# A change to a kernel

A Trainium2 kernel in Tile for eight cores. Each change is traced through the code before it is run; then its result is given, and at the end why.

## The inputs

From the reference program:

~~~python
D_MODEL = 2048
BATCH = 1
SEQ = 512
DEPTH = 1
PLE_DIM = 256
A_HEADS = 16
A_KV_GROUPS = 4
A_REP = A_HEADS // A_KV_GROUPS
HEAD_DIM = 64
A_WIDTH = A_HEADS * HEAD_DIM
A_KV_WIDTH = A_KV_GROUPS * HEAD_DIM
CMP_LEN = 32
CMP_STRIDE = 16
CMP_RATIO = CMP_LEN // CMP_STRIDE
SEL_BLOCK = 64
SEL_TOP_N = 16
WINDOW = 512
Q_BLOCK = 128
FORCE_BONUS = 1000.0
B_WIDTH = D_MODEL // 2
B_GROUPS = 8
B_GROUP_DIM = B_WIDTH // B_GROUPS
B_CHUNK = 128
N_BRANCHES = 2
NEG = -1e30
EPS = 1e-6
IN_SPLITS = [A_WIDTH,
             6 * A_KV_WIDTH,
             3 * A_HEADS,
             A_WIDTH,
             2 * B_WIDTH,
             B_WIDTH,
             N_BRANCHES * D_MODEL]
IN_WIDTH = int(sum(IN_SPLITS))
SPLIT_IDX = [int(c) for c in np.cumsum(IN_SPLITS)[:-1]]
kernel_name = "hybrid_nsa_gmlp_gated_block"
_drawn_inputs = setup_float32
def setup_float32(seed: int = 0) -> dict:
    key = jax.random.key(0)
    ks = jax.random.split(key, 24)
    f32 = jnp.float32
    nrm = lambda k, shape, sc: jax.random.normal(k, shape, f32) * sc
    L = DEPTH
    return {
        "x": nrm(ks[0], (BATCH, SEQ, D_MODEL), 1.0),
        "p": nrm(ks[1], (DEPTH, BATCH, SEQ, PLE_DIM), 1.0),
        "norm_g": 1.0 + nrm(ks[2], (L, D_MODEL), 0.05),
        "w_in": nrm(ks[3], (L, D_MODEL, IN_WIDTH), D_MODEL ** -0.5),
        "cmp_pe_k": nrm(ks[4], (L, CMP_LEN, HEAD_DIM), 0.1),
        "cmp_w1_k": nrm(ks[5], (L, CMP_LEN, HEAD_DIM, HEAD_DIM), (CMP_LEN * HEAD_DIM) ** -0.5),
        "cmp_w2_k": nrm(ks[6], (L, HEAD_DIM, HEAD_DIM), HEAD_DIM ** -0.5),
        "cmp_pe_v": nrm(ks[7], (L, CMP_LEN, HEAD_DIM), 0.1),
        "cmp_w1_v": nrm(ks[8], (L, CMP_LEN, HEAD_DIM, HEAD_DIM), (CMP_LEN * HEAD_DIM) ** -0.5),
        "cmp_w2_v": nrm(ks[9], (L, HEAD_DIM, HEAD_DIM), HEAD_DIM ** -0.5),
        "ln_v_g": 1.0 + nrm(ks[10], (L, B_WIDTH), 0.05),
        "ln_v_b": nrm(ks[11], (L, B_WIDTH), 0.02),
        "sgu_w": nrm(ks[12], (L, B_GROUPS, B_CHUNK, B_CHUNK), B_CHUNK ** -0.5),
        "sgu_b": 1.0 + nrm(ks[13], (L, B_GROUPS, B_CHUNK), 0.05),
        "w_up_a": nrm(ks[14], (L, A_WIDTH, D_MODEL), A_WIDTH ** -0.5),
        "w_up_b": nrm(ks[15], (L, B_WIDTH, D_MODEL), B_WIDTH ** -0.5),
        "w_out": nrm(ks[16], (L, D_MODEL, D_MODEL), D_MODEL ** -0.5),
        "w_ple": nrm(ks[17], (L, PLE_DIM, D_MODEL), PLE_DIM ** -0.5),
        "w_ple_gate": nrm(ks[18], (L, D_MODEL, D_MODEL), D_MODEL ** -0.5),
        "final_g": 1.0 + nrm(ks[19], (D_MODEL,), 0.05),
    }
def setup_float32(seed=0):
    import zlib
    import numpy as np
    out = dict(_drawn_inputs(seed))
    spreads = {}
    factors = {'norm_g': 2.693,
     'cmp_pe_k': 8.0,
     'cmp_w1_k': 4.451,
     'cmp_w2_k': 4.421,
     'cmp_pe_v': 21.044,
     'ln_v_g': 8.0,
     'ln_v_b': 33.621,
     'sgu_b': 6.026}
    for name, (base, spread) in spreads.items():
        noise = np.random.default_rng([zlib.crc32(name.encode()), seed]).standard_normal(out[name].shape)
        drawn = base * np.exp(spread * noise) if base else spread * noise
        out[name] = __import__('jax').numpy.asarray(drawn.astype(out[name].dtype))
    for name, factor in factors.items():
        out[name] = (out[name] * factor).astype(out[name].dtype)
    return out
def setup_inputs():
    return {k: jnp.asarray(v).astype(jnp.bfloat16) for k, v in setup_float32(0).items()}
~~~

## The kernel

This version passes the check below. Parts that the changes do not touch are left out, as marked.

~~~python
import numpy as np
from concourse import mybir
import concourse.bass as bass
ALL = ("core_a", "core_b", "hbm")
BF = mybir.dt.bfloat16
F32 = mybir.dt.float32
A = mybir.AluOpType
AF = mybir.ActivationFunctionType
AX = mybir.AxisListType.X
NEG = -1e30
EPS = 1e-6
OQ, OKV, OG, OZA, OUV, OZB, OM = 0, 1024, 2560, 2608, 3632, 5680, 6704
# ... lines 13 to 27 left out
def kernel(tc, ins, outs):
    nc = tc.nc
    ds = bass.ds
    slopes = np.array([[2.0 ** (-(r + 0.5)), 2.0 ** (-(r + 1.0))] for r in range(8)], dtype=np.float32)
    slope_tab = nc.inline_tensor(slopes, name="slope_tab")
    w_in = ins["w_in"]
    def after(dma, inst):
        tc.add_manual_dep(dma.ins, inst.ins.name, mybir.DependencyInfo(mybir.DependencyClass.Sync, mybir.DependencyReason.DATA))
    with (
        tc.sbuf_pool(name="big", bufs=1) as P,
        tc.sbuf_pool(name="work", bufs=3) as W,
        tc.psum_pool(name="pacc", bufs=3) as PA,
        tc.psum_pool(name="ptr", bufs=2) as PT,
        tc.psum_pool(name="ps", bufs=2) as PS,
        tc.psum_pool(name="pv", bufs=1) as PV,
# ... lines 43 to 49 stand in the diff
        win3 = lambda off, n: w_in[0, :, ds(off, n)].rearrange("(c p) f -> p c f", p=128)
        gTb = P.tile([128, 2], BF, name="gTb")
        nc.scalar.dma_start(out=gTb[:], in_=ins["norm_g"][0, :].rearrange("(c p) -> p c", p=128))
        sl = P.tile([128, 2], F32, name="sl")
# ... lines 54 to 62 stand in the diff
        xTp = [P.tile([128, 8, 512], BF, name=f"xT{j}", tag=f"xT{j}") for j in range(2)]
        ssall = P.tile([128, 8, 4], F32, name="ssall")
        kvall = P.tile([128, 8, 512], BF, name="kvall", tag="g8a")
        call = P.tile([64, 8, 32], BF, name="call")
        stall = P.tile([128, 8, 24], F32, name="stall")
# ... lines 68 to 70 left out
        shared = [*xTp, ssall, kvall, call, stall, oball, *oaall, *mall]
        def gather(dst, src, pat="R p f -> S p R f"):
            cc, slot = cur
            s = next(slot)
            inc = cc.remote_dma_broadcast_einops(dst, src, remote_sem=s, repeat=pat)
            cc.wait_inc(s, inc, acquire=[dst])
        def xT(c):
            return xTp[c % 2][:, c // 2, :]
        CH = [0, 2, 4, 6, 8, 10, 12, 14, 1, 3, 5, 7, 9, 11, 13, 15]
        with tc.collective(replica_groups=[list(range(8))], shared_outs=[t[:] for t in shared], sems=len(shared) + 1) as cc:
            cur = (cc, iter(cc.sems))
# ... lines 82 to 112 stand in the diff
            pe = P.tile([32, 64], BF, name="pe")
            def wcmp(k, sx):
                for dst, nm, rr in ((w1, "cmp_w1_", "l d e -> d l e"), (pe, "cmp_pe_", None), (w2, "cmp_w2_", None)):
                    src = ins[nm + sx][0]
                    nc.sync.dma_start(out=dst[:], in_=src.rearrange(rr) if rr else src, cond=(kap == k))
            wcmp(0, "k")
            wq, _ = wload("wq", OQ + 128 * pid, 128)
            wu, _ = wload("wu", OUV + 128 * pid, 128)
            wcmp(1, "v")
            wv, _ = wload("wv", OUV + 1024 + 128 * pid, 128)
            xownT = P.tile([128, 2, 512], BF, name="xownT")
            nc.vector.tensor_copy(xownT[:].rearrange("p n t -> p (n t)"), tx[:])
            pid_v = nc.vector.partition_id()
# ... lines 126 to 129 left out
            D = W.tile([128, 512], F32, name="D", tag="f2", bufs=4)
# ... lines 131 to 135 left out
            nc.gpsimd.affine_select(out=rowv[:], in_=rowv[:], pattern=[[128, 4]], compare_op=A.is_ge, fill=0.0, base=-31, channel_multiplier=1)
            T = P.tile([128, 2, 512], F32, name="T")
            Tc = P.tile([128, 4, 2, 32], F32, name="Tc")
            def bias_tables(h):
                nc.gpsimd.tensor_scalar(T[:, h, :], D[:], sl[:, h:h + 1], None, A.mult)
# ... lines 141 to 154 stand in the diff
            r = P.tile([128, 4], F32, name="r")
            nc.gpsimd.tensor_tensor(r[:], ms[:], nhalf[:], A.pow)
            bias_tables(0)
# ... lines 158 to 160 left out
            nc.vector.tensor_copy(rh[:], r[:])
            nc.vector.tensor_copy(rhl[:, 0, :], rh[:])
            nc.vector.tensor_sub(rhl[:, 1, :], r[:], rhl[:, 0, :])
# ... lines 164 to 170 stand in the diff
                nc.tensor.matmul(pR[:], lhsT=ones[:], rhs=dgf[:, a * 512:(a + 1) * 512], start=(a == 0), stop=(a == 1))
            R = P.tile([128, 512], F32, name="R")
            nc.vector.tensor_copy(R[:], pR[:])
            def gate_evac(acc, name):
                z = W.tile([128, 512], F32, name="mz", tag="f2", bufs=4)
                nc.vector.tensor_mul(z[:], acc[:], R[:])
# ... lines 177 to 183 stand in the diff
                nc.tensor.matmul(kvA[:], lhsT=wkv[:, c, 0:128], rhs=xT(c), start=(c == 0), stop=(c == 15))
            for c in CH:
                nc.tensor.matmul(kvB[0:112, :], lhsT=wkv[:, c, 128:240], rhs=xT(c), start=(c == 0), stop=(c == 15))
            kvp = P.tile([128, 512], BF, name="kvp")
            cp = P.tile([64, 32], BF, name="cp")
            cT = W.tile([128, 512], F32, name="cT", tag="f2", bufs=4)
            gl = P.tile([128, 512], BF, name="gl")
            nc.vector.tensor_mul(kvp[64:128, :], kvA[64:128, :], R[64:128, :])
            nc.vector.tensor_mul(cT[0:64, :], kvA[0:64, :], R[0:64, :])
# ... lines 193 to 199 stand in the diff
            nc.sync.dma_start(out=lng[:], in_=ins["ln_v_g"][0:1, :].to_broadcast([128, 128]))
            nc.sync.dma_start(out=lnb[:], in_=ins["ln_v_b"][0:1, :].to_broadcast([128, 128]))
            sgw = P.tile([128, 128], BF, name="sgw")
# ... lines 203 to 220 stand in the diff
                nc.tensor.transpose(pp[:, 64 + i * 48:64 + (i + 1) * 48], gl[64:112, i * 128:(i + 1) * 128], ident[64:112, 64:112])
            peT = P.tile([64, 32], F32, name="peT")
# ... lines 223 to 233 stand in the diff
                    kc[:, hh, :, :], cT[0:64, :].rearrange("p (n l) -> p n l", l=16),
                    peT[:, 16 * hh:16 * hh + 16].unsqueeze(1).to_broadcast([64, 32, 16]), A.add)
# ... lines 236 to 375 stand in the diff
                for h in range(2):
                    if b == 0 and h == 0:
                        sbs[qb] = (W.tile([128, 4], F32, name="mx"), [])
                    mx, lst = sbs[qb]
                    qq = qd if h == b else qc
                    s = PS.tile([128, 512], F32, name="s")
                    nc.tensor.matmul(s[:, 0:nk], lhsT=qq[64 * b:64 * b + 64, qb * 128:(qb + 1) * 128],
                                     rhs=kx[64 * b:64 * b + 64, 0:nk], start=True, stop=True)
                    sb = W.tile([128, 512], F32, name="sb", bufs=4)
                    a = b * 2 + h
                    nc.vector.tensor_tensor_reduce(sb[:, 0:nk], s[:, 0:nk], T[:, h, (3 - qb) * 128:512], 1.0, 3e38,
                                                   A.add, A.min, mx[:, a:a + 1])
                    lst.append(sb)
            def exps(qb):
                nk = (qb + 1) * 128
                mx, lst = sbs[qb]
                prs = []
# ... lines 393 to 399 left out
                tps = PT.tile([128, 1024], BF, name="tp")
# ... lines 401 to 411 left out
            def pvmm(qb, b, prT, pvp):
                for h in range(2):
                    for kb in range(qb + 1):
                        o = (h * (qb + 1) + kb) * 128
                        nc.tensor.matmul(pvp[:, 1 + b, h, :], lhsT=prT[:, o:o + 128], rhs=vn[:, kb, 64 * b:64 * b + 64],
                                         start=(kb == 0), stop=(kb == qb))
            oaT = P.tile([128, 512], BF, name="oaT")
            def combine(qb, pvp):
# ... lines 420 to 426 stand in the diff
            def outp(qb, tm):
                po = PS.tile([128, 512], F32, name="s")
                tmf = tm[:].rearrange("p b h f -> p b (h f)")
# ... lines 430 to 436 stand in the diff
            sums = P.tile([128, 4, 3, 2], F32, name="sums")
            pcT = P.tile([32, 8, 128], BF, name="pcT")
            def cmp_attn2():
                nc.vector.reduce_sum(sums[:, :, 0, :], pcx[:].rearrange("p (i h) n -> p i h n", h=2), AX)
                ptc = PT.tile([128, 1024], BF, name="tp")
# ... lines 442 to 449 stand in the diff
                    nc.tensor.matmul(pvps[qb][:, 0, h, :], lhsT=pcT[:, qb * 2 + h, :], rhs=vc[:], start=True, stop=True)
# ... lines 451 to 495 stand in the diff
                    acc = PA.tile([128, 2, 256], F32, name="acc")
                    for c in range(8):
                        nc.tensor.matmul(acc[:, 1, :], lhsT=wupb[:, c, n * 128:(n + 1) * 128], rhs=oball[:, c, hf * 256:(hf + 1) * 256], start=(c == 0), stop=(c == 7))
                    for c in range(8):
                        nc.tensor.matmul(acc[:, 0, :], lhsT=wupa[:, c, n * 128:(n + 1) * 128], rhs=oaall[hf][:, c, :], start=(c == 0), stop=(c == 7))
                    m1 = W.tile([128, 256], F32, name="m1", tag="f1", bufs=6)
                    m2 = W.tile([128, 256], F32, name="m2", tag="f1", bufs=6)
                    nc.vector.scalar_tensor_tensor(m1[:], tmb[n][:, hf * 256:(hf + 1) * 256], 1.0, acc[:, 1, :], A.add, A.mult)
                    nc.vector.scalar_tensor_tensor(m2[:], tma[n][:, hf * 256:(hf + 1) * 256], 1.0, acc[:, 0, :], A.add, A.mult)
                    nc.vector.tensor_add(mT[hf][:, n, :], m1[:], m2[:])
                gather(mall[hf][:], mT[hf][:].rearrange("p n t -> p (n t)"))
            pT = P.tile([128, 2, 512], BF, name="pT")
            tpp = PT.tile([128, 1024], BF, name="tp")
            for c in range(2):
                for i in range(4):
                    nc.tensor.transpose(tpp[:, c * 512 + i * 128:c * 512 + (i + 1) * 128], pt[:, i, c * 128:(c + 1) * 128], ident[:])
            nc.scalar.activation(pT[:].rearrange("p c t -> p (c t)"), tpp[:], AF.Copy, scale=0.5)
        x2all = [P.tile([128, 8, 512], BF, name=f"x2all{h}", tag="g8" + "ab"[h]) for h in range(2)]
        fin = [P.tile([128, 2, 8, 256], BF, name=f"fin{j}", tag=f"xT{j}") for j in range(2)]
        finS = P.tile([128, 4, 9], F32, name="finS")
        nc.vector.memset(finS[:, :, 8:9], 2048 * EPS)
        with tc.collective(replica_groups=[list(range(8))], shared_outs=[x2all[0][:], x2all[1][:], fin[0][:], fin[1][:], finS[:, :, 0:8]], sems=10) as cc:
            cur = (cc, iter(cc.sems))
            x2T = [P.tile([128, 2, 256], BF, name=f"x2T{h}") for h in range(2)]
            for hf in range(2):
                ma = mall[hf][:].rearrange("p r (n t) -> p (r n) t", n=2)
                for n in range(2):
                    acc = PA.tile([128, 512], F32, name="acc")
                    for c in range(16):
                        nc.tensor.matmul(acc[:, 0:256], lhsT=wog[:, c, n * 128:(n + 1) * 128], rhs=ma[:, c, :], start=(c == 0), stop=(c == 15))
                    nc.vector.tensor_add(x2T[hf][:, n, :], acc[:, 0:256], xownT[:, n, hf * 256:(hf + 1) * 256])
                gather(x2all[hf][:], x2T[hf][:].rearrange("p n t -> p (n t)"))
            def finish(i):
                last = i == 3
                tot = W.tile([128, 1], F32, name="tot")
                nc.vector.reduce_sum(tot[:], finS[:, i, :], AX)
                fr = W.tile([128, 1], F32, name="fr")
                nc.gpsimd.tensor_tensor(fr[:], tot[:], nhalf[:, 0:1], A.pow)
                ot = P.tile([128, 8, 256], BF, name="ot", tag="w4", bufs=5)
                orow = outs[0][0, i * 128:(i + 1) * 128, :]
                fi = fin[i // 2][:, i % 2, :, :]
                if last:
                    nc.scalar.activation(ot[:, 0:4, :], fi[:, 0:4, :], AF.Copy, scale=fr[:, 0:1])
                    nc.vector.tensor_scalar(ot[:, 4:8, :], fi[:, 4:8, :], fr[:, 0:1], None, A.mult)
                    nc.sync.dma_start(out=orow[:, 1024:2048], in_=ot[:, 4:8, :].rearrange("p r f -> p (r f)"))
                    nc.scalar.dma_start(out=orow[:, 0:1024], in_=ot[:, 0:4, :].rearrange("p r f -> p (r f)"))
                else:
                    nc.vector.tensor_scalar(ot[:], fi, fr[:, 0:1], None, A.mult)
                    nc.sync.dma_start(out=orow, in_=ot[:].rearrange("p r f -> p (r f)"))
            fgs = P.tile([128, 256], F32, name="fgs")
            nc.vector.tensor_scalar(fgs[:], fg[:], 2048.0 ** 0.5, None, A.mult)
            for i in range(4):
                hf, ii = i // 2, i % 2
                xa = x2all[hf][:].rearrange("p r (n t) -> p (r n) t", n=2)
                acc = PA.tile([128, 2, 256], F32, name="acc")
                for c in range(2):
                    nc.tensor.matmul(acc[:, 1, :], lhsT=pT[:, c, i * 128:(i + 1) * 128], rhs=wple[:, c, :], start=(c == 0), stop=(c == 1))
                px = PT.tile([128, 1024], BF, name="tp")
                for n in range(2):
                    nc.tensor.transpose(px[:, n * 128:(n + 1) * 128], x2T[hf][:, n, ii * 128:(ii + 1) * 128], ident[:])
                for c in range(16):
                    nc.tensor.matmul(acc[:, 0, :], lhsT=xa[:, c, ii * 128:(ii + 1) * 128], rhs=wog[:, 16 + c, :], start=(c == 0), stop=(c == 15))
                tg = W.tile([128, 256], F32, name="tg", tag="f1", bufs=6)
                nc.scalar.activation(tg[:], acc[:, 0, :], AF.Tanh, scale=0.5)
                y = W.tile([128, 256], F32, name="y", tag="f1", bufs=6)
                nc.vector.scalar_tensor_tensor(y[:], tg[:], 1.0, acc[:, 1, :], A.add, A.mult)
                x3 = W.tile([128, 256], F32, name="x3", tag="f1", bufs=6)
# ... lines 563 to 565 left out
                sq = W.tile([128, 256], F32, name="sq", tag="f1", bufs=6)
                ss = P.tile([128, 1], F32, name=f"ss{i}")
                nc.scalar.activation(sq[:], x3[:], AF.Square, accum_out=ss[:])
                gather(fin[i // 2][:, i % 2, :, :], fs[:])
                gather(finS[:, i, 0:8], ss[:], "R p f -> S p (R f)")
# ... lines 571 to 574 left out
~~~

## The check

Each version is built for the chip and then run in the instruction-level simulator with its race detector on. The run must end, and the outputs must be finite and agree with the reference within bounds. A version can fail by a data race, a semaphore race, a deadlock, NaN or inf, wrong values, a read of memory that it has not written, or a refusal by the build. The simulator fills memory that was never written with NaN and refuses most reads of bytes that still belong to an earlier tile. Tile gives a tile its slot at its first write; tiles of one tag take their slots in the order in which the code first writes them, while other ready work may be reordered; a deadlock over slots is found when the kernel is built.

## Change 1, to the kernel above

~~~diff
--- before.py
+++ after.py
@@ -43,7 +43,9 @@
         tc.manual_schedule(),
     ):
         xown = P.tile([128, 4, 256], BF, name="xown")
-        nc.sync.dma_start(out=xown[:], in_=ins["x"][0].rearrange("(i p) f -> p i f", p=128))
+        xsrc = ins["x"][0].rearrange("(i p) f -> p i f", p=128)
+        for i in range(2):
+            nc.sync.dma_start(out=xown[:, 2 * i:2 * i + 2, :], in_=xsrc[:, 2 * i:2 * i + 2, :])
         pid = nc.sync.partition_id()
         kap = pid % 2
         kvoff = OKV + 256 * kap + 64 * (pid // 2)
@@ -54,9 +56,15 @@
         pid_a = nc.scalar.partition_id()
         nc.scalar.dma_start(out=sl[:], in_=slope_tab[ds(pid_a, 1), :].to_broadcast([128, 2]))
         def wload(name, off, n):
-            t = P.tile([128, 16, n], BF, name=name, tag="w4" if n == 128 else "w8", bufs=5 if n == 128 else 2)
+            t = P.tile([128, 16, n], BF, name=name, tag="w4", bufs=5)
             return t, nc.sync.dma_start(out=t[:], in_=win3(off, n))
-        wma, _ = wload("wma", OM + 256 * pid, 256)
+        wm, wms = [], []
+        for k, nm in enumerate("ab"):
+            wm.append(P.tile([128, 16, 256], BF, name="wm" + nm))
+            wms.append(w_in[0, :, ds(OM + 2048 * k + 256 * pid, 256)].rearrange("(c e p) f -> p e c f", p=128, e=2))
+        def wm_load(k, e):
+            return nc.sync.dma_start(out=wm[k][:].rearrange("p (c e) f -> p e c f", e=2)[:, e], in_=wms[k][:, e])
+        wm_load(0, 0)
         ident = P.tile([128, 128], BF, name="ident")
         nc.gpsimd.memset(ident[:], 0.0)
         nc.gpsimd.affine_select(out=ident[:], in_=ident[:], pattern=[[-1, 128]], compare_op=A.not_equal, fill=1.0, base=0, channel_multiplier=1)
@@ -82,31 +90,35 @@
             gT = P.tile([128, 2], F32, name="gT")
             nc.vector.tensor_copy(gT[:], gTb[:])
             tx = PT.tile([128, 1024], BF, name="tp")
+            xs = [P.tile([128, 512], BF, name=f"xs{n}") for n in range(2)]
             for n in range(2):
                 for i in range(4):
                     nc.tensor.transpose(tx[:, n * 512 + i * 128:n * 512 + (i + 1) * 128], xown[:, i, n * 128:(n + 1) * 128], ident[:])
             warm = PS.tile([128, 512], F32, name="s")
-            for _ in range(36):
+            for _ in range(25):
                 nc.tensor.matmul(warm[:, 0:128], lhsT=ident[:], rhs=ident[:], start=True, stop=True)
-            xs = [P.tile([128, 512], BF, name=f"xs{n}") for n in range(2)]
-            nc.vector.tensor_scalar(xs[0][:], tx[:, 0:512], gT[:, 0:1], None, A.mult)
-            ev1 = nc.scalar.activation(xs[1][:], tx[:, 512:1024], AF.Copy, scale=gT[:, 1:2])
-            for hf in range(2):
-                gather(xTp[0][:, :, hf * 256:(hf + 1) * 256], xs[0][:, hf * 256:(hf + 1) * 256])
-            gather(xTp[1][:], xs[1][:])
+            for n in range(2):
+                nc.vector.tensor_scalar(xs[n][:, 0:256], tx[:, n * 512:n * 512 + 256], gT[:, n:n + 1], None, A.mult)
+                ev = nc.scalar.activation(xs[n][:, 256:512], tx[:, n * 512 + 256:n * 512 + 512], AF.Copy, scale=gT[:, n:n + 1])
+                if n == 0:
+                    for hf in range(2):
+                        gather(xTp[0][:, :, hf * 256:(hf + 1) * 256], xs[0][:, hf * 256:(hf + 1) * 256])
+                    after(wm_load(1, 0), ev)
             ssp = P.tile([128, 4], F32, name="ssp")
             jk = W.tile([128, 512], F32, name="jk", tag="f2", bufs=4)
             jk2 = W.tile([128, 512], F32, name="jk2", tag="f2", bufs=4)
             for i in range(2):
                 nc.scalar.activation(jk[:, i * 256:(i + 1) * 256], xown[:, i, :], AF.Square, accum_out=ssp[:, i:i + 1])
                 evs = nc.vector.tensor_tensor_reduce(jk2[:, i * 256:(i + 1) * 256], xown[:, 2 + i, :], xown[:, 2 + i, :], 1.0, 0.0,
-                                               A.mult, A.add, ssp[:, 2 + i:3 + i])
+                                                     A.mult, A.add, ssp[:, 2 + i:3 + i])
             gather(ssall[:], ssp[:])
-            wkv = P.tile([128, 16, 240], BF, name="wkv", tag="w8", bufs=2)
+            gather(xTp[1][:], xs[1][:])
+            after(wm_load(0, 1), evs)
+            wm_load(1, 1)
+            wkv = P.tile([128, 16, 240], BF, name="wkv")
             kvsrc = w_in[0, :, ds(kvoff, 1536)].rearrange("(c p) (b f) -> p c b f", p=128, f=512)[:, :, :, 0:64]
             for b, o in ((0, 0), (2, 64), (1, 128)):
-                d = nc.sync.dma_start(out=wkv[:, :, o:o + 64], in_=kvsrc[:, :, b, :])
-                after(d, evs)
+                nc.sync.dma_start(out=wkv[:, :, o:o + 64], in_=kvsrc[:, :, b, :])
             nc.sync.dma_start(out=wkv[:, :, 192:240], in_=win3(OG, 48))
             w1 = P.tile([64, 32, 64], BF, name="w1")
             w2 = P.tile([64, 64], BF, name="w2")
@@ -141,14 +153,16 @@
                 nc.gpsimd.affine_select(out=T[:, h, :], in_=T[:, h, :], pattern=[[-1, 512]], compare_op=A.is_ge, fill=-NEG, base=384, channel_multiplier=1)
                 nc.gpsimd.tensor_scalar(Tc[:, :, h, :], Dc[:], sl[:, h:h + 1], None, A.mult)
                 nc.gpsimd.affine_select(out=Tc[:, :, h, :], in_=Tc[:, :, h, :], pattern=[[128, 4], [-16, 32]], compare_op=A.is_ge, fill=-NEG, base=-31, channel_multiplier=1)
-            acca = [PA.tile([128, 512], F32, name="acc") for n in range(2)]
-            def mm_ma(cs):
-                for t in ((0, 256), (256, 512)) if cs[0] == 0 else ((0, 512),):
+            accm = [[PA.tile([128, 512], F32, name="acc") for n in range(2)], None]
+            def mm_m(k, cs, ts):
+                for t0, t1 in ts:
                     for n in range(2):
                         for c in cs:
-                            nc.tensor.matmul(acca[n][:, t[0]:t[1]], lhsT=wma[:, c, n * 128:(n + 1) * 128], rhs=xT(c)[:, t[0]:t[1]],
-                                             start=(c == 0 and t[0] == 0), stop=(c == 15))
-            mm_ma(CH[0:8])
+                            nc.tensor.matmul(accm[k][n][:, t0:t1], lhsT=wm[k][:, c, n * 128:(n + 1) * 128], rhs=xT(c)[:, t0:t1],
+                                             start=(c == 0 and t0 == 0), stop=(c == 15))
+            mm_m(0, CH[0:8], ((0, 256), (256, 512)))
+            accm[1] = [PA.tile([128, 512], F32, name="acc"), PS.tile([128, 512], F32, name="s")]
+            mm_m(1, CH[0:8], ((0, 512),))
             ms = P.tile([128, 4], F32, name="ms")
             nc.vector.reduce_sum(ms[:], ssall[:].rearrange("p r i -> p i r"), AX)
             nc.vector.tensor_scalar(ms[:], ms[:], 1.0 / 2048, EPS, A.mult, A.add)
@@ -164,7 +178,6 @@
             dg = W.tile([128, 8, 128], BF, name="dg", tag="f2", bufs=4)
             for a in range(8):
                 nc.vector.tensor_scalar(dg[:, a, :], ident[:], rhl[:, a // 4, a % 4:a % 4 + 1], None, A.mult)
-            mm_ma(CH[8:16])
             pR = PS.tile([128, 512], F32, name="s")
             dgf = dg[:].rearrange("p a f -> p (a f)")
             for a in range(2):
@@ -177,7 +190,11 @@
                 t = P.tile([128, 512], BF, name=name)
                 nc.scalar.activation(t[:], z[:], AF.Tanh, scale=0.5)
                 return t
-            tma = [gate_evac(acca[n], f"tma{n}") for n in range(2)]
+            tm_ = []
+            for k in range(2):
+                mm_m(k, CH[8:16], ((0, 512),))
+                tm_.append([gate_evac(accm[k][n], f"tm{k}{n}") for n in range(2)])
+            tma, tmb = tm_
             kvA = PA.tile([128, 512], F32, name="acc")
             kvB = PA.tile([128, 512], F32, name="acc")
             for c in CH:
@@ -193,7 +210,7 @@
             kvi = nc.vector.tensor_mul(kvp[0:64, :], kvB[0:64, :], R[0:64, :])
             gather(kvall[:], kvp[:])
             nc.vector.tensor_mul(gl[64:112, :], kvB[64:112, :], R[64:112, :])
-            wzb, d = wload("wzb", OZB + 128 * pid, 128)
+            wza, d = wload("wza", OZA + 128 * pid, 128)
             after(d, kvi)
             lng = P.tile([128, 128], BF, name="lng")
             lnb = P.tile([128, 128], BF, name="lnb")
@@ -203,18 +220,34 @@
             nc.sync.dma_start(out=sgw[:], in_=ins["sgu_w"][0, 0])
             sgb = P.tile([1, 4, 128], BF, name="sgb")
             nc.sync.dma_start(out=sgb[:], in_=ins["sgu_b"][0:1, 0:1, :].to_broadcast([1, 4, 128]))
-            wza, _ = wload("wza", OZA + 128 * pid, 128)
-            def proj(wt, lo, n=128):
+            due = []
+            step = [0]
+            def later(n, fn):
+                due.append((step[0] + n, fn))
+            def tick():
+                step[0] += 1
+                for e in [e for e in due if e[0] <= step[0]]:
+                    due.remove(e)
+                    e[1]()
+            def proj(wt, lo, done, n=128):
                 acc = PA.tile([128, 512], F32, name="acc")
                 for k, c in enumerate(CH):
                     nc.tensor.matmul(acc[:], lhsT=wt[:, c, lo:lo + n], rhs=xT(c), start=(k == 0), stop=(k == 15))
                     yield
-                proj.acc = acc
-            def run(g):
-                for _ in g:
-                    pass
-                return proj.acc
-            aq = run(proj(wq, 0))
+                done(acc)
+            def f2(name):
+                return W.tile([128, 512], F32, name=name, tag="f2", bufs=4)
+            res = {}
+            def q_done(aq):
+                qd = P.tile([128, 512], BF, name="qd")
+                qc = P.tile([128, 512], BF, name="qc")
+                nc.vector.scalar_tensor_tensor(qd[:], aq[:], -0.125, R[:], A.mult, A.mult)
+                nc.vector.tensor_copy(qc[0:64, :], qd[64:128, :])
+                nc.vector.tensor_copy(qc[64:128, :], qd[0:64, :])
+                res["q"] = (qd, qc)
+            for _ in proj(wq, 0, q_done):
+                pass
+            qd, qc = res["q"]
             pp = PT.tile([128, 1024], BF, name="tp")
             nc.tensor.transpose(pp[0:64, 0:32], pe[:], ident[0:32, 0:32])
             for i in range(4):
@@ -223,11 +256,6 @@
             nc.vector.tensor_copy(peT[:], pp[0:64, 0:32])
             gs = P.tile([128, 4, 3, 16], F32, name="gs")
             nc.scalar.activation(gs[:].rearrange("p i b h -> p (i b h)"), pp[:, 64:256], AF.Tanh, scale=0.5)
-            qd = P.tile([128, 512], BF, name="qd")
-            qc = P.tile([128, 512], BF, name="qc")
-            nc.vector.scalar_tensor_tensor(qd[:], aq[:], -0.125, R[:], A.mult, A.mult)
-            nc.vector.tensor_copy(qc[0:64, :], qd[64:128, :])
-            nc.vector.tensor_copy(qc[64:128, :], qd[0:64, :])
             kc = P.tile([64, 2, 32, 16], BF, name="kc")
             for hh in range(2):
                 nc.gpsimd.tensor_tensor(
@@ -236,140 +264,169 @@
             gsel = P.tile([128, 4, 3, 2], F32, name="gsel")
             nc.vector.tensor_scalar(gsel[:], gs[:, :, :, ds(2 * pid_v, 2)], 1.0, None, A.add)
             nc.vector.tensor_tensor(gsel[:, :, 0, :], gsel[:, :, 0, :], rowv[:].unsqueeze(2).to_broadcast([128, 4, 2]), A.mult)
-            gu = proj(wu, 0)
-            for _ in range(8):
-                next(gu)
-            ph = PS.tile([128, 512], F32, name="s")
-            for l in range(32):
-                hh, ll = l // 16, l % 16
-                nc.tensor.matmul(ph[0:64, 0:31], lhsT=w1[:, l, :], rhs=kc[:, hh, hh:hh + 31, ll], start=(l == 0), stop=(l == 31))
-            hid = P.tile([64, 32], BF, name="hid")
-            hth = P.tile([64, 32], F32, name="hth")
-            nc.scalar.activation(hth[:, 0:31], ph[0:64, 0:31], AF.Tanh, scale=0.5)
-            nc.vector.scalar_tensor_tensor(hid[:, 0:31], hth[:, 0:31], 1.0, ph[0:64, 0:31], A.add, A.mult)
-            nc.vector.memset(cp[:], 0.0)
-            au = run(gu)
-            pc = PS.tile([128, 512], F32, name="s")
-            nc.tensor.matmul(pc[0:64, 0:31], lhsT=w2[:], rhs=hid[:, 0:31], start=True, stop=True)
-            cpi = nc.vector.tensor_scalar(cp[:, 0:31], pc[0:64, 0:31], 0.5, None, A.mult)
-            gather(call[:], cp[:])
-            wmb, d = wload("wmb", OM + 2048 + 256 * pid, 256)
-            after(d, cpi)
+            def compress_a():
+                ph = PS.tile([128, 512], F32, name="s")
+                for l in range(32):
+                    hh, ll = l // 16, l % 16
+                    nc.tensor.matmul(ph[0:64, 0:31], lhsT=w1[:, l, :], rhs=kc[:, hh, hh:hh + 31, ll], start=(l == 0), stop=(l == 31))
+                hid = P.tile([64, 32], BF, name="hid")
+                hth = P.tile([64, 32], F32, name="hth")
+                nc.scalar.activation(hth[:, 0:31], ph[0:64, 0:31], AF.Tanh, scale=0.5)
+                nc.vector.scalar_tensor_tensor(hid[:, 0:31], hth[:, 0:31], 1.0, ph[0:64, 0:31], A.add, A.mult)
+                nc.vector.memset(cp[:], 0.0)
+                later(3, lambda: compress_b(hid))
+            def compress_b(hid):
+                pc = PS.tile([128, 512], F32, name="s")
+                nc.tensor.matmul(pc[0:64, 0:31], lhsT=w2[:], rhs=hid[:, 0:31], start=True, stop=True)
+                cpi = nc.vector.tensor_scalar(cp[:, 0:31], pc[0:64, 0:31], 0.5, None, A.mult)
+                gather(call[:], cp[:])
+                wzb, d = wload("wzb", OZB + 128 * pid, 128)
+                after(d, cpi)
+                res["wzb"] = wzb
+            def u_done(au):
+                uu = P.tile([128, 512], F32, name="uu")
+                nc.vector.tensor_mul(uu[:], au[:], R[:])
+                sq = f2("usq")
+                nc.scalar.activation(sq[:], uu[:], AF.Square)
+                def more():
+                    nc.gpsimd.tensor_scalar(sq[:], sq[:], 0.044715, 1.0, A.mult, A.add)
+                    nc.gpsimd.tensor_tensor(sq[:], sq[:], uu[:], A.mult)
+                    def th():
+                        t = f2("ut")
+                        nc.scalar.activation(t[:], sq[:], AF.Tanh, scale=0.7978845608028654)
+                        nc.gpsimd.tensor_scalar(t[:], t[:], 1.0, None, A.add)
+                        nc.gpsimd.tensor_tensor(uu[:], t[:], uu[:], A.mult)
+                        res["u"] = uu
+                    later(6, th)
+                later(2, more)
+            gv = P.tile([128, 4, 128], F32, name="gv")
+            st = P.tile([128, 4, 6], F32, name="st")
+            def vproj():
+                pvn = PA.tile([128, 512], F32, name="acc")
+                for i in range(4):
+                    for k, c in enumerate(CH):
+                        nc.tensor.matmul(pvn[:, i * 128:(i + 1) * 128], lhsT=xT(c)[:, i * 128:(i + 1) * 128], rhs=wv[:, c, :], start=(k == 0), stop=(k == 15))
+                        if k % 4 == 3:
+                            yield
+                    nc.vector.tensor_scalar(gv[:, i, :], pvn[:, i * 128:(i + 1) * 128], r[:, i:i + 1], None, A.mult)
+                gvf = gv[:].rearrange("p i f -> p (i f)")
+                sq = f2("vsq")
+                nc.scalar.activation(sq[:], gvf, AF.Square)
+                def more():
+                    nc.vector.tensor_scalar(sq[:], sq[:], 1.0 / 0.044715, None, A.add)
+                    nc.vector.tensor_tensor(sq[:], sq[:], gvf, A.mult)
+                    t = f2("vt")
+                    nc.scalar.activation(t[:], sq[:], AF.Tanh, scale=0.7978845608028654 * 0.044715)
+                    def fin_():
+                        nc.vector.scalar_tensor_tensor(gvf, t[:], 1.0, gvf, A.add, A.mult)
+                        for i in range(4):
+                            sti = nc.vector.bn_stats(st[:, i, :], gv[:, i, :])
+                        gather(stall[:], st[:].rearrange("p i s -> p (i s)"))
+                        late_loads(sti)
+                        later(9, sgu1)
+                    later(4, fin_)
+                later(2, more)
             def wload2(name, c):
                 t = P.tile([128, c, 256], BF, name=name + "_sb", **(dict(tag="w4", bufs=5) if c == 8 else {}))
-                nc.sync.dma_start(out=t[:], in_=ins[name][0].rearrange("(c p) f -> p c f", p=128))
-                return t
-            uu = W.tile([128, 512], F32, name="uu", tag="f2", bufs=4)
-            nc.vector.tensor_mul(uu[:], au[:], R[:])
-            gu = W.tile([128, 512], F32, name="gu", tag="f2", bufs=4)
-            nc.scalar.activation(gu[:], uu[:], AF.Gelu_apprx_tanh)
-            kx = P.tile([128, 512], BF, name="kx")
-            vx = P.tile([128, 512], BF, name="vx")
-            cx = P.tile([64, 2, 32], BF, name="cx")
-            ksl = (pid_v // 2) * 2
-            nc.vector.tensor_copy(vx[:], kvall[:, ds(ksl + 1, 1), :].rearrange("p a f -> p (a f)"))
-            nc.vector.tensor_copy(kx[:], kvall[:, ds(ksl, 1), :].rearrange("p a f -> p (a f)"))
-            vc = P.tile([32, 64], BF, name="vc")
-            pcx = P.tile([128, 8, 32], BF, name="pcx")
-            pvn = PA.tile([128, 512], F32, name="acc")
-            gv = P.tile([128, 4, 128], F32, name="gv")
-            st = P.tile([128, 4, 6], F32, name="st")
-            for i in range(4):
-                for c in CH:
-                    nc.tensor.matmul(pvn[:, i * 128:(i + 1) * 128], lhsT=xT(c)[:, i * 128:(i + 1) * 128], rhs=wv[:, c, :], start=(c == 0), stop=(c == 15))
-                if i == 1:
-                    ptv = PT.tile([128, 1024], BF, name="tp")
-                    for b in range(4):
-                        nc.tensor.transpose(ptv[:, b * 128:(b + 1) * 128], vx[:, b * 128:(b + 1) * 128], ident[:])
-                    vn = P.tile([128, 4, 128], BF, name="vn")
-                    nc.vector.tensor_copy(vn[:].rearrange("p b f -> p (b f)"), ptv[:, 0:512])
-                if i == 2:
-                    nc.vector.tensor_copy(cx[:], call[:, ds(ksl, 2), :])
-                    ptw = PT.tile([128, 1024], BF, name="tp")
-                    nc.tensor.transpose(ptw[0:32, 512:576], cx[:, 1, :], ident[0:64, 0:64])
-                    nc.scalar.copy(vc[:], ptw[0:32, 512:576])
-            psc = PS.tile([128, 512], F32, name="s")
-            for qb in range(4):
-                for h in range(2):
-                    o = (qb * 2 + h) * 32
-                    qq = qd if h == 0 else qc
-                    nc.tensor.matmul(psc[:, o:o + 32], lhsT=qq[0:64, qb * 128:(qb + 1) * 128], rhs=cx[:, 0, :], start=True, stop=True)
-            sc = P.tile([128, 8, 32], F32, name="sc")
-            nc.vector.tensor_add(sc[:].rearrange("p a n -> p (a n)"), psc[:, 0:256], Tc[:].rearrange("p a h n -> p (a h n)"))
-            mc = P.tile([128, 8], F32, name="mc")
-            nc.vector.tensor_reduce(mc[:], sc[:], AX, A.min)
-            nc.vector.tensor_tensor(sc[:], sc[:], mc[:].unsqueeze(2).to_broadcast([128, 8, 32]), A.subtract)
-            for i in range(4):
-                nc.scalar.activation(gv[:, i, :], pvn[:, i * 128:(i + 1) * 128], AF.Gelu_apprx_tanh, scale=r[:, i:i + 1])
-                sti = nc.vector.bn_stats(st[:, i, :], gv[:, i, :])
-            gather(stall[:], st[:].rearrange("p i s -> p (i s)"))
-            nc.scalar.activation(pcx[:], sc[:], AF.Exp, scale=-1.0)
+                return t, nc.sync.dma_start(out=t[:], in_=ins[name][0].rearrange("(c p) f -> p c f", p=128))
             wog = P.tile([128, 32, 256], BF, name="wog", tag="x16")
             pt = P.tile([128, 4, 256], BF, name="pt")
-            d = nc.sync.dma_start(out=pt[:], in_=ins["p"][0, 0].rearrange("(i p) f -> p i f", p=128))
-            after(d, sti)
-            wple = wload2("w_ple", 2)
             fg = P.tile([128, 256], BF, name="fg")
-            nc.sync.dma_start(out=fg[:], in_=ins["final_g"][:].unsqueeze(0).to_broadcast([128, 256]))
-            nc.sync.dma_start(out=wog[:, 0:16, :], in_=ins["w_out"][0].rearrange("(c p) f -> p c f", p=128))
-            sil = {}
-            tmb = []
-            def silu2(wt, name):
-                yield from proj(wt, 0)
-                acc = proj.acc
-                z = W.tile([128, 512], F32, name=name + "z", tag="f2", bufs=4)
-                nc.vector.tensor_mul(z[:], acc[:], R[:])
-                t = W.tile([128, 512], F32, name=name + "t", tag="f2", bufs=4)
-                nc.scalar.activation(t[:], z[:], AF.Tanh, scale=0.5)
-                o = P.tile([128, 512], BF, name=name + "o")
-                nc.vector.scalar_tensor_tensor(o[:], t[:], 1.0, z[:], A.add, A.mult)
-                sil[name] = o
-            def merge_b(n):
-                yield from proj(wmb, n * 128)
-                tmb.append(gate_evac(proj.acc, f"tmb{n}"))
-            def sgu():
-                lmv = P.tile([128, 4, 2], F32, name="lmv")
+            def late_loads(sti):
+                res["wupa"], d = wload2("w_up_a", 8)
+                after(d, sti)
+                res["wupb"], _ = wload2("w_up_b", 8)
+                nc.sync.dma_start(out=pt[:], in_=ins["p"][0, 0].rearrange("(i p) f -> p i f", p=128))
+                res["wple"], _ = wload2("w_ple", 2)
+                nc.sync.dma_start(out=fg[:], in_=ins["final_g"][:].unsqueeze(0).to_broadcast([128, 256]))
+                nc.sync.dma_start(out=wog[:, 0:16, :], in_=ins["w_out"][0].rearrange("(c p) f -> p c f", p=128))
+                nc.sync.dma_start(out=wog[:, 16:32, :], in_=ins["w_ple_gate"][0].rearrange("(c p) f -> p c f", p=128))
+            def silu2(name):
+                def done(acc):
+                    z = f2(name + "z")
+                    nc.vector.tensor_mul(z[:], acc[:], R[:])
+                    t = f2(name + "t")
+                    nc.scalar.activation(t[:], z[:], AF.Tanh, scale=0.5)
+                    def fin_():
+                        o = P.tile([128, 512], BF, name=name + "o")
+                        nc.vector.scalar_tensor_tensor(o[:], t[:], 1.0, z[:], A.add, A.mult)
+                        res[name] = o
+                    later(4, fin_)
+                return done
+            lmv = P.tile([128, 4, 2], F32, name="lmv")
+            rs = P.tile([128, 4], F32, name="rs")
+            vb = P.tile([128, 4, 128], BF, name="vb")
+            wsT = P.tile([128, 128], BF, name="wsT")
+            def sgu1():
                 stp = P.tile([128, 4, 8, 6], F32, name="stp")
                 nc.vector.tensor_copy(stp[:], stall[:].rearrange("p r (i s) -> p i r s", s=6))
                 for i in range(4):
                     nc.vector.bn_aggr(lmv[:, i, :], stp[:, i, :, :])
-                rs = P.tile([128, 4], F32, name="rs")
-                nc.vector.tensor_scalar(rs[:], lmv[:, :, 1], EPS, None, A.add)
+                nc.vector.tensor_scalar(rs[:], lmv[:, :, 1], 4 * EPS, None, A.add)
                 nc.gpsimd.affine_select(out=sgw[:], in_=sgw[:], pattern=[[-1, 128]], compare_op=A.is_ge, fill=0.0, base=0, channel_multiplier=1)
                 nc.gpsimd.tensor_tensor(rs[:], rs[:], nhalf[:], A.pow)
-                yield
-                vh = P.tile([128, 4, 128], F32, name="vh")
+                later(5, sgu2)
+            def sgu2():
                 for i in range(4):
-                    nc.vector.tensor_scalar(vh[:, i, :], gv[:, i, :], lmv[:, i, 0:1], rs[:, i:i + 1], A.subtract, A.mult)
-                vb = P.tile([128, 4, 128], BF, name="vb")
-                nc.gpsimd.tensor_tensor(vh[:], vh[:], lng[:].unsqueeze(1).to_broadcast([128, 4, 128]), A.mult)
-                nc.gpsimd.tensor_tensor(vb[:], vh[:], lnb[:].unsqueeze(1).to_broadcast([128, 4, 128]), A.add)
+                    nc.vector.tensor_scalar(gv[:, i, :], gv[:, i, :], lmv[:, i, 0:1], rs[:, i:i + 1], A.subtract, A.mult)
+                nc.gpsimd.tensor_tensor(gv[:], gv[:], lng[:].unsqueeze(1).to_broadcast([128, 4, 128]), A.mult)
+                nc.gpsimd.tensor_tensor(vb[:], gv[:], lnb[:].unsqueeze(1).to_broadcast([128, 4, 128]), A.add)
                 pw = PT.tile([128, 1024], BF, name="tp")
                 nc.tensor.transpose(pw[:, 0:128], sgw[:], ident[:])
-                wsT = P.tile([128, 128], BF, name="wsT")
                 nc.scalar.copy(wsT[:], pw[:, 0:128])
-                yield
+            def sgu3():
                 uz = P.tile([128, 512], BF, name="uz")
-                nc.gpsimd.tensor_tensor(uz[:], gu[:], sil["zb"][:], A.mult)
+                nc.gpsimd.tensor_tensor(uz[:], res["u"][:], res["zb"][:], A.mult)
                 psv = PA.tile([128, 512], F32, name="acc")
                 nc.tensor.matmul(psv[:], lhsT=ones[0:1, :], rhs=sgb[:].rearrange("p i f -> p (i f)"), start=True, stop=False)
                 for i in range(4):
                     nc.tensor.matmul(psv[:, i * 128:(i + 1) * 128], lhsT=vb[:, i, :], rhs=wsT[:], start=False, stop=(i == 3))
                 obT = P.tile([128, 512], BF, name="obT")
-                nc.vector.scalar_tensor_tensor(obT[:], psv[:], 0.25, uz[:], A.mult, A.mult)
+                nc.vector.scalar_tensor_tensor(obT[:], psv[:], 0.125, uz[:], A.mult, A.mult)
                 gather(oball[:], obT[:])
-                yield
             def fillers():
-                yield from silu2(wza, "za")
-                yield from silu2(wzb, "zb")
-                for n in range(2):
-                    yield from merge_b(n)
+                yield from proj(wu, 0, u_done)
+                yield from vproj()
+                yield from proj(wza, 0, silu2("za"))
+                yield from proj(res["wzb"], 0, silu2("zb"))
             fl = fillers()
             def fill(n):
                 for _ in range(n):
-                    if next(fl, 1):
-                        return
-            sg = sgu()
+                    tick()
+                    next(fl, None)
+            fill(8)
+            compress_a()
+            kx = P.tile([128, 512], BF, name="kx")
+            vx = P.tile([128, 512], BF, name="vx")
+            cx = P.tile([64, 2, 32], BF, name="cx")
+            ksl = (pid_v // 2) * 2
+            nc.vector.tensor_copy(kx[:], kvall[:, ds(ksl, 1), :].rearrange("p a f -> p (a f)"))
+            nc.vector.tensor_copy(vx[:], kvall[:, ds(ksl + 1, 1), :].rearrange("p a f -> p (a f)"))
+            vn = P.tile([128, 4, 128], BF, name="vn")
+            vc = P.tile([32, 64], BF, name="vc")
+            pcx = P.tile([128, 8, 32], BF, name="pcx")
+            def vtrans():
+                ptv = PT.tile([128, 1024], BF, name="tp")
+                for b in range(4):
+                    nc.tensor.transpose(ptv[:, b * 128:(b + 1) * 128], vx[:, b * 128:(b + 1) * 128], ident[:])
+                nc.scalar.copy(vn[:].rearrange("p b f -> p (b f)"), ptv[:, 0:512])
+            def cmp_attn1():
+                nc.vector.tensor_copy(cx[:], call[:, ds(ksl, 2), :])
+                ptw = PT.tile([128, 1024], BF, name="tp")
+                nc.tensor.transpose(ptw[0:32, 512:576], cx[:, 1, :], ident[0:64, 0:64])
+                nc.scalar.copy(vc[:], ptw[0:32, 512:576])
+                psc = PS.tile([128, 512], F32, name="s")
+                for qb in range(4):
+                    for h in range(2):
+                        o = (qb * 2 + h) * 32
+                        qq = qd if h == 0 else qc
+                        nc.tensor.matmul(psc[:, o:o + 32], lhsT=qq[0:64, qb * 128:(qb + 1) * 128], rhs=cx[:, 0, :], start=True, stop=True)
+                sc = P.tile([128, 8, 32], F32, name="sc")
+                nc.vector.tensor_add(sc[:].rearrange("p a n -> p (a n)"), psc[:, 0:256], Tc[:].rearrange("p a h n -> p (a h n)"))
+                mc = P.tile([128, 8], F32, name="mc")
+                nc.vector.tensor_reduce(mc[:], sc[:], AX, A.min)
+                nc.vector.tensor_tensor(sc[:], sc[:], mc[:].unsqueeze(2).to_broadcast([128, 8, 32]), A.subtract)
+                nc.scalar.activation(pcx[:], sc[:], AF.Exp, scale=-1.0)
             sbs = {}
             def scores(qb, b):
                 nk = (qb + 1) * 128
@@ -420,7 +477,7 @@
                 co = W.tile([128, 3, 2], F32, name="co")
                 nc.vector.reciprocal(co[:], sums[:, qb, :, :])
                 nc.vector.tensor_mul(co[:], co[:], gsel[:, qb, :, :])
-                tm = W.tile([128, 3, 2, 64], BF, name="tm")
+                tm = W.tile([128, 3, 2, 64], BF, name="tm", bufs=4)
                 nc.vector.tensor_tensor(tm[:].rearrange("p b h f -> p (b h) f"), pvp[:].rearrange("p b h f -> p (b h) f"),
                                         co[:].rearrange("p b h -> p (b h)").unsqueeze(2).to_broadcast([128, 6, 64]), A.mult)
                 return tm
@@ -430,7 +487,7 @@
                 for b in range(3):
                     nc.tensor.matmul(po[:, 0:128], lhsT=tmf[:, b, :], rhs=ident[:], start=(b == 0), stop=(b == 2))
                 nc.vector.scalar_tensor_tensor(oaT[:, qb * 128:(qb + 1) * 128], po[:, 0:128], 0.125,
-                                               sil["za"][:, qb * 128:(qb + 1) * 128], A.mult, A.mult)
+                                               res["za"][:, qb * 128:(qb + 1) * 128], A.mult, A.mult)
                 if qb % 2 == 1:
                     hf = qb // 2
                     gather(oaall[hf][:], oaT[:, hf * 256:(hf + 1) * 256])
@@ -442,8 +499,8 @@
                 for a in range(8):
                     nc.tensor.transpose(ptc[0:32, a * 128:(a + 1) * 128], pcx[:, a, :], ident[:])
                 nc.scalar.copy(pcT[:].rearrange("p a n -> p (a n)"), ptc[0:32, :])
-            FL = (2, 3, 3, 3)
-            prs, prTs, pvps, tms = {}, {}, {}, {}
+            FL = (2, 2, 2, 2)
+            prs, prTs, pvps, pend = {}, {}, {}, []
             def v0(qb):
                 pvps[qb] = PV.tile([128, 3, 2, 64], F32, name="pv")
                 for h in range(2):
@@ -451,45 +508,51 @@
                 pvmm(qb, 0, prTs[qb, 0], pvps[qb])
             def v1(qb):
                 pvmm(qb, 1, prTs[qb, 1], pvps[qb])
-                tms[qb] = combine(qb, pvps[qb])
-            fill(6)
+                pend.append((qb, combine(qb, pvps[qb])))
+            def flush_out():
+                if pend and "za" in res:
+                    outp(*pend.pop(0))
+            fill(2)
             scores(0, 0)
             fill(3)
             scores(0, 1)
-            cmp_attn2()
+            vtrans()
             prs[0] = exps(0)
             for qb in range(4):
                 f = FL[qb]
                 if qb < 3:
                     fill(f)
                     scores(qb + 1, 0)
-                if qb == 2:
-                    next(sg, None)
                 fill(f)
                 if qb:
                     v1(qb - 1)
                 fill(f)
+                if qb == 0:
+                    cmp_attn1()
+                    fill(f)
                 prTs[qb, 0] = transp(qb, 0, prs[qb])
                 if qb < 3:
                     fill(f)
                     scores(qb + 1, 1)
-                if qb in (0, 1):
-                    next(sg, None)
-                if qb:
-                    fill(f)
-                    outp(qb - 1, tms[qb - 1])
+                if qb == 0:
+                    cmp_attn2()
+                fill(f)
+                flush_out()
                 prTs[qb, 1] = transp(qb, 1, prs[qb])
                 if qb < 3:
                     prs[qb + 1] = exps(qb + 1)
                 fill(f)
+                flush_out()
                 v0(qb)
                 fill(f)
             v1(3)
-            fill(1000)
-            outp(3, tms[3])
-            wupb = wload2("w_up_b", 8)
-            wupa = wload2("w_up_a", 8)
-            nc.sync.dma_start(out=wog[:, 16:32, :], in_=ins["w_ple_gate"][0].rearrange("(c p) f -> p c f", p=128))
+            for k in range(4):
+                if k == 1:
+                    sgu3()
+                flush_out()
+                fill(8)
+            assert not due and not pend
+            wupa, wupb, wple = res["wupa"], res["wupb"], res["wple"]
             mT = [P.tile([128, 2, 256], BF, name=f"mT{h}") for h in range(2)]
             for hf in range(2):
                 for n in range(2):
~~~

### Trace

1. Hunks in order.
   - `xown` loads in two DMAs.
   - `wload` always uses tag w4. `wm` (two 8 KiB tiles) loads in even/odd chunk halves, and tag w8 goes.
   - `xs` evacuation is split by column half, the ssall gather precedes xTp[1], and wkv gets its own 7.5 KiB.
   - `mm_m` opens accm[0] (two PA banks) and accm[1] (one PA, one PS), closed after R.
   - wza now loads first. proj takes a callback, with `later`/`tick` as a step queue.
   - Compression, u, v and SGU become callbacks. The hardware Gelu becomes Square/Tanh, the constants become 4*EPS and 0.125, and `uu` moves to P.
   - tm has bufs=4; FL, the attention loop and the tail change; wupa/wupb load early.

2. xown and wm. `xsrc[:, 2i:2i+2, :]` for i=0,1 covers all four blocks. Source "(c e p) f -> p e c f" gives row (2c+e)*128+p. The destination "(c e)" is chunk 2c+e, shape [128,8,256] on both sides, so they match. e=0 holds chunks 0,2,..,14, which is CH[0:8]; e=1 holds the rest. The last column is 6704+2048+256*7+256 = 10800 = IN_WIDTH, in bounds. All four halves are issued: (0,0), (1,0), (0,1), (1,1).

3. xs and gathers. xs[n][:,0:256] comes from VectorE and [:,256:512] from ScalarE, and the gathers read exactly those bytes. Do both engines meet in tx's bank? They touch one tile, and Tile orders same-bank accesses of two engines. Semaphores: shared has 2+1+1+1+1+1+2+2 = 11 entries, so 12 sems. Gathers: xTp0 twice, ssall, xTp1, kvall, call, stall, oball, oaall twice, mall twice = 12. Each takes its own.

4. Open accumulation groups. mm_m(0) with (0,256): c=0 starts and clears the whole bank's bits. With (256,512) start is False, so c=0 finds clear bits and overwrites, as the Trainium skill's PSUM page states for matmuls without first_mm. mm_m(1) starts at c=0 over 512 columns. Three PA banks are then taken. PS holds warm and accm[1][1]; pR, third "s", takes warm's slot, whose writers are earlier in the TensorE stream. kvA and kvB need accm[0] slots, whose readers in gate_evac precede them. ph takes pR's slot, released after the copy into R. No cycle appears.

5. Step numbers. fill(8) ends at 8; compress_a queues b for 11. fill(2) gives 10 and fill(3) gives 13, so compress_b runs at 11 and sets res["wzb"]. wu uses calls 1 to 16; u_done is at 17, `more` at 19, `th` at 25 sets res["u"]. vproj uses 17 to 32; at 33 the last gv is written, `more` runs at 35, fin_ at 39, sgu1 at 48, sgu2 at 53. wza uses 33 to 48. At 49 res["wzb"] is read, and it exists. wzb uses 49 to 64, zb finishes at 69.

6. The attention loop. qb=0: scores(1,0) after 15, cmp_attn1 after 19 (call was gathered at 11), cmp_attn2 after 23, v0(0) after 27, end 29. So vn, vc, pcT and sums are written before v0 and combine. qb=1: v1(0) after 33, v0(1) after 41, end 43. The single PV bank is read by combine(0) before it is rewritten. qb=2: v1(1) after 47; at 53 the tick sets res["za"] and flush_out runs outp(0); outp(1) follows after 55, end 57. qb=3: v1(2) after 59, outp(2) after 63, v0(3) after 65, end 67. Tail: outp(3), fill to 75, then sgu3 with u, zb, vb and wsT all present. At the assert due and pend are empty. At most two tm are pending against four slots.

7. Tag f2, four slots. Order: jk, jk2, D, dg, four mz, cT, usq, ut, vsq, vt, zaz, zat, zbz, zbt. mz2 takes D's slot; the second bias_tables call is unseen, but the old cT needed the same slot after D. vsq (33) takes mz3's slot and vt (35) takes cT's, read by the kc add long before. zaz (49) takes usq's, last read at 25. zbz (65) takes vsq's, last read at 35. All releases precede.

8. Tag w4, five slots: wq, wu, wv, wza, wzb. wupa at 39 takes wq, done before step 1; wupb takes wu, done at 16. The four ot tiles take wv, wza, wzb and wupb, whose readers are earlier. The sync queue's manual waits (ev, evs, kvi, cpi, sti) name instructions already emitted, and none depends on a later sync load.

9. sb and mx. exps(0) precedes scores(1,0), exps(1) precedes scores(2,0), exps(2) precedes scores(3,0). Four sb suffice.

10. Arithmetic. u: (0.044715u²+1)u through tanh(0.79788·), then (1+t)u = 2·gelu. The factor 0.25 becomes 0.125, correct. v: (v²+1/0.044715)v with scale 0.79788*0.044715 is the same argument; gv becomes 2·gelu, mean doubles, variance is four times, and 4*EPS restores the normalised value. Are gv's in-place writes safe? bn_stats reads gv before sgu2 overwrites it, and the stall gather reads st. GpSimd's new operands (sq, t, uu, gv) are all SBUF.

11. vproj. Each i starts its own 128 columns at k=0, clearing the bank's bits, but earlier columns are complete and only bits clear. VectorE reading columns i while TensorE writes i+1 shares a tile and bank, so Tile orders it.

12. Space. w8 gives back 16 KiB; wm and wkv take 23.5. uu adds 2 KiB, vh gives 2 back, tm adds 0.75: about 8.25 KiB more. The tiles in lines 68–70 and 393–411 are unseen, so the total cannot be formed. This stays the open risk of a build refusal.

13. Forecast: no printed line gives a fault. The riskiest new access is the wzb read at step 49, closed by `res["wzb"] = wzb` at step 11; the residual doubt is SBUF room. The version should pass.

Verdict before the run: it passes the check (chance of passing: 78 in 100).

### Result

The version was refused by the build.

~~~text
ValueError: Not enough space for pool "work" with 33.375 kb per partition, max_allocated=0 in MemoryType.SB. There was 28.625 kb per partition left
Pool allocated at kernel.py:46
~~~

## Trying a fix

Step 12 named this fault as its open risk. The message supplies the total: pool "work" needs 33.375 kb and finds 28.625 kb left after "big", 4.75 short, of the 8.25 KiB counted there. A repair must free 4.75 KiB: one w4 slot, the needless fourth `tm` and one dead `vx` do so without shrinking `wm` or `wkv`.

~~~diff
--- before.py
+++ after.py
@@ -57,5 +57,5 @@
         nc.scalar.dma_start(out=sl[:], in_=slope_tab[ds(pid_a, 1), :].to_broadcast([128, 2]))
         def wload(name, off, n):
-            t = P.tile([128, 16, n], BF, name=name, tag="w4", bufs=5)
+            t = P.tile([128, 16, n], BF, name=name, tag="w4", bufs=4)
             return t, nc.sync.dma_start(out=t[:], in_=win3(off, n))
         wm, wms = [], []
@@ -328,5 +328,5 @@
                 later(2, more)
             def wload2(name, c):
-                t = P.tile([128, c, 256], BF, name=name + "_sb", **(dict(tag="w4", bufs=5) if c == 8 else {}))
+                t = P.tile([128, c, 256], BF, name=name + "_sb", **(dict(tag="w4", bufs=4) if c == 8 else {}))
                 return t, nc.sync.dma_start(out=t[:], in_=ins[name][0].rearrange("(c p) f -> p c f", p=128))
             wog = P.tile([128, 32, 256], BF, name="wog", tag="x16")
@@ -376,5 +376,5 @@
                 nc.scalar.copy(wsT[:], pw[:, 0:128])
             def sgu3():
-                uz = P.tile([128, 512], BF, name="uz")
+                uz = P.tile([128, 512], BF, name="uz", tag="vxuz")
                 nc.gpsimd.tensor_tensor(uz[:], res["u"][:], res["zb"][:], A.mult)
                 psv = PA.tile([128, 512], F32, name="acc")
@@ -398,5 +398,5 @@
             compress_a()
             kx = P.tile([128, 512], BF, name="kx")
-            vx = P.tile([128, 512], BF, name="vx")
+            vx = P.tile([128, 512], BF, name="vx", tag="vxuz")
             cx = P.tile([64, 2, 32], BF, name="cx")
             ksl = (pid_v // 2) * 2
@@ -478,5 +478,5 @@
                 nc.vector.reciprocal(co[:], sums[:, qb, :, :])
                 nc.vector.tensor_mul(co[:], co[:], gsel[:, qb, :, :])
-                tm = W.tile([128, 3, 2, 64], BF, name="tm", bufs=4)
+                tm = W.tile([128, 3, 2, 64], BF, name="tm", bufs=3)
                 nc.vector.tensor_tensor(tm[:].rearrange("p b h f -> p (b h) f"), pvp[:].rearrange("p b h f -> p (b h) f"),
                                         co[:].rearrange("p b h -> p (b h)").unsqueeze(2).to_broadcast([128, 6, 64]), A.mult)
@@ -595,5 +595,5 @@
                 fr = W.tile([128, 1], F32, name="fr")
                 nc.gpsimd.tensor_tensor(fr[:], tot[:], nhalf[:, 0:1], A.pow)
-                ot = P.tile([128, 8, 256], BF, name="ot", tag="w4", bufs=5)
+                ot = P.tile([128, 8, 256], BF, name="ot", tag="w4", bufs=4)
                 orow = outs[0][0, i * 128:(i + 1) * 128, :]
                 fi = fin[i // 2][:, i % 2, :, :]
~~~

The patch frees 4 + 0.75 + 1 = 5.75 KiB, one more than is missing. With four w4 slots, wzb takes wq's, wupa wu's and wupb wv's; every reader stands earlier in the code. At most two `tm` wait, and `uz` follows the transposes of `vx`. No cycle over slots results. The remaining risks are a left-out user of w4 and a fault at run time that the build refusal hid. Chance of passing: 82 in 100.

The patched version passed the check.

The run confirms that 5.75 KiB freed is enough for the build and that no slot cycle or hidden fault appears; no hunk was run alone, and the patched version was not run on a chip. The patch cures the shortage. It gives up the spare fifth w4 slot, the fourth `tm`, and the separate buffer of `uz`, which must now follow the `vx` transposes. Another place was the `wm` pair, dead after the gate matmuls.

## Why change 1 failed

Pools share one SBUF budget per partition, so what `big` takes is missing for `work`. Before the change `wma`, `wkv` and `wmb` rotated through the two 8 KiB slots of tag w8. That sharing protected the total: with the growth counted in step 12 and the shortage in the message, the earlier kernel had by subtraction about 3.5 KiB spare.

On a chip. The build refuses this version, so no program exists and nothing reaches a chip.

The trace in hindsight. Step 12 had the right growth, "about 8.25 KiB more", yet stopped at "the total cannot be formed", and step 13 still forecast a pass. It assumed that spare room would cover the growth.

A near total was within reach. Printed shapes, with those the gathers and matmuls imply for `oball`, `oaall` and `mall`, put `big` at roughly 176 KiB, if `oball` has the tag g8b that the second `x2all` tile uses. `work` shows f2 8, sb 8, f1 6 and tm 3, 25 KiB, and `pvmm` implies up to 2 KiB for each `prT`. The Trainium skill's SBUF page gives about 208 KiB usable, so the growth should have led the ranking.

The slot rotation in step 7 and the twelve semaphores in step 3 agree with the run of the patched version. Step 8's rotation is over five slots, and the patch leaves four. Its order of loads also showed slack: `wq` is dead before `wzb` is loaded, so four w4 slots suffice.

To carry over. When a change replaces tiles that shared a tag with tiles of their own, add the bytes gained and set them against an estimated pool total before anything else. Also look for slots beyond the most tiles ever live at once, and for dead tiles whose slots later tiles could reuse.
